# A change to a kernel

A Trainium2 kernel in raw Bass. Each change is traced through the code before it is run; then its result is given, and at the end why.

## The inputs

From the reference program:

~~~python
D_MODEL = 1024
BATCH = 1
SEQ = 512
DEPTH = 2
N_MIXERS = 2
N_CONV = (DEPTH + 1) // 2
N_ATTN = DEPTH // 2
CONV_WIDTH = 31
N_HEADS = 16
HEAD_DIM = D_MODEL // N_HEADS
BLOCK_Q = 128
PEER_HEADS = 8
PEER_DQ = 256
PEER_DQH = PEER_DQ // 2
N_KEYS = 128
N_EXPERTS = N_KEYS * N_KEYS
PEER_TOPK = 16
PEER_CHUNK = 128
ADA_CHUNKS = 6
EPS = 1e-6
kernel_name = 'hybrid_conv_stickbreak_peer_adaln'
_drawn_inputs = setup_inputs
def setup_inputs(seed: int = 0) -> dict:
    key = jax.random.key(seed)
    ks = jax.random.split(key, 24)
    D = D_MODEL
    n = jax.random.normal
    f = jnp.float32
    inv = D ** -0.5
    return {
        'x': n(ks[0], (BATCH, SEQ, D), f),
        'c': n(ks[1], (BATCH, D), f),
        'ada_w': n(ks[2], (DEPTH, D, ADA_CHUNKS * D), f) * (0.5 * inv),
        'ada_b': n(ks[3], (DEPTH, ADA_CHUNKS * D), f) * 0.01,
        'norm_mix_g': 1.0 + 0.02 * n(ks[4], (DEPTH, D), f),
        'norm_ffn_g': 1.0 + 0.02 * n(ks[5], (DEPTH, D), f),
        'cv_w_in': n(ks[6], (N_CONV, D, 2 * D), f) * inv,
        'cv_b_in': n(ks[7], (N_CONV, 2 * D), f) * 0.01,
        'cv_w_dw': n(ks[8], (N_CONV, CONV_WIDTH, D), f) * CONV_WIDTH ** -0.5,
        'cv_b_dw': n(ks[9], (N_CONV, D), f) * 0.01,
        'cv_ln_g': 1.0 + 0.02 * n(ks[10], (N_CONV, D), f),
        'cv_ln_b': n(ks[11], (N_CONV, D), f) * 0.01,
        'cv_w_out': n(ks[12], (N_CONV, D, D), f) * inv,
        'cv_b_out': n(ks[13], (N_CONV, D), f) * 0.01,
        'sb_w_qkv': n(ks[14], (N_ATTN, D, 3 * N_HEADS * HEAD_DIM), f) * inv,
        'sb_w_o': n(ks[15], (N_ATTN, N_HEADS * HEAD_DIM, D), f) * (N_HEADS * HEAD_DIM) ** -0.5,
        'pk_w_q': n(ks[16], (DEPTH, D, PEER_HEADS * PEER_DQ), f) * inv,
        'pk_keys': n(ks[17], (DEPTH, PEER_HEADS, 2, N_KEYS, PEER_DQH), f) * PEER_DQH ** -0.5,
        'pk_u': n(ks[18], (DEPTH, N_EXPERTS, D), f) * inv,
        'pk_v': n(ks[19], (DEPTH, N_EXPERTS, D), f),
        'final_g': 1.0 + 0.02 * n(ks[20], (D,), f),
    }
def setup_inputs(seed=0):
    import zlib
    import numpy as np
    out = dict(_drawn_inputs(seed))
    spreads = {}
    factors = {'norm_mix_g': 2.736,
     'cv_b_in': 4.221,
     'cv_b_dw': 3.205,
     'cv_ln_g': 2.922,
     'cv_ln_b': 4.126,
     'cv_b_out': 3.014,
     'final_g': 2.939}
    for name, (base, spread) in spreads.items():
        noise = np.random.default_rng([zlib.crc32(name.encode()), seed]).standard_normal(out[name].shape)
        drawn = base * np.exp(spread * noise) if base else spread * noise
        out[name] = __import__('jax').numpy.asarray(drawn.astype(out[name].dtype))
    for name, factor in factors.items():
        out[name] = (out[name] * factor).astype(out[name].dtype)
    return out
~~~

## The kernel

This version passes the check below. Parts that the changes do not touch are left out, as marked.

~~~python
from contextlib import ExitStack, contextmanager
import concourse.bass as bass
from concourse import mybir
F32 = mybir.dt.float32
I32 = mybir.dt.int32
U32 = mybir.dt.uint32
ALU = mybir.AluOpType
ACT = mybir.ActivationFunctionType
AX = mybir.AxisListType
P = 128
D = 1024
SEQ = 512
DEPTH = 2
KB = D // P
TILES = SEQ // P
HALF = 2 * P
WIDTH = 31
HEADS = 16
HD = D // HEADS
PAIRS = HEADS // 2
PH = 8
NK = 128
TOPK = 16
PICKS = PH * TOPK
EPS = 1e-6
LOWEST = -3.0e38
NC = 256
CHUNK = KB * NC
UR = 8
VR = 4
BATCH = 8
BATCHES = PICKS // BATCH
ROUNDS = 4
ROUND = NK // ROUNDS
GROUPS = ROUND
GROUP = HALF // GROUPS
PER_BATCH = NK // (2 * BATCHES)
EARLY = 4
COLS = {}
_at = 0
for _name, _n in (("c", KB), ("g_mix", DEPTH * KB), ("g_ffn", DEPTH * KB), ("b_in", 2 * KB), ("w_dw", KB * WIDTH),
                  ("b_dw", KB), ("ln_g", KB), ("ln_b", KB)):
    COLS[_name] = (_at, _n)
    _at += _n
N_COLS = _at
CHAIN = [("ada", 0, 0, 12), ("ada", 0, 1, 6),
# ... lines 47 to 52 left out
BASE = {}
# ... lines 54 to 57 left out
ADA_CHUNKS = 6 * D // NC
ADA_PART = ADA_CHUNKS // 2
ASIDE = 6
SH1, SC1, G1, SH2, SC2, G2 = range(0, ADA_CHUNKS, D // NC)
class Steps:
    def __init__(self, engine, sem, met):
        self.engine, self.sem, self.met, self.count, self.static = engine, sem, met, 0, 0
    def apart(self):
        self.engine.sem_inc(self.met, 1)
    def __call__(self, instruction):
        instruction.then_inc(self.sem, 1)
        self.count = self.count + 1
        self.static += 1
        self.engine.wait_ge(self.sem, self.count)
    def behind(self, instruction):
        instruction.then_inc(self.sem, 1)
        self.engine.wait_ge(self.sem, self.count)
        self.count = self.count + 1
        self.static += 1
    def free(self, instruction):
        instruction.then_inc(self.sem, 1)
        self.count = self.count + 1
        self.static += 1
    def settle(self):
        self.engine.wait_ge(self.sem, self.count)
    @contextmanager
    def loop(self, times, per):
        base, static = self.count, self.static
        with self.engine.Fori(0, times) as i:
            self.count = i * per + base
            yield i
            assert self.static - static == per, (self.static - static, per)
        self.count, self.static = base + times * per, static + times * per
assert GROUPS == ROUND and GROUP * ROUND <= 512 and BATCHES % 2 == 0
def build(nc, a, out):
    with ExitStack() as ctx:
        def sb(name, shape, dt=F32):
            return ctx.enter_context(nc.sbuf_tensor(name, shape, dt))
        def ps(name):
            return ctx.enter_context(nc.psum_tensor(name, [P, 512], F32))
        def sem(name):
            return ctx.enter_context(nc.semaphore(name))
        x = sb("x", [P, TILES, D])
        mod_rows = sb("mod_rows", [P, 3 * D])
        g1_row, sh2_row, sc2_row = (mod_rows[:, i * D:(i + 1) * D] for i in range(3))
        g2_row = sb("g2_row", [P, D])
        u_rows = sb("u_rows", [P, UR, D])
        v_rows = sb("v_rows", [P, VR, D])
        weights = sb("weights", [P, 2, CHUNK])
        h_rows = sb("h_rows", [P, 2, D])
        h_t = sb("h_t", [P, KB, HALF])
        scratch = sb("scratch", [P, 2 * D + 10 * NK])
        region = sb("region", [P, 2 * ROUND * HALF])
        cols = sb("cols", [P, N_COLS])
        mod_cols = sb("mod_cols", [P, 4, KB])
        c_act = sb("c_act", [P, KB])
        c_pad = sb("c_pad", [P, KB, 2 * ADA_CHUNKS - 1])
        ada_rows = sb("ada_rows", [ADA_CHUNKS, NC])
        ada_bias = sb("ada_bias", [ADA_CHUNKS, NC])
# ... lines 117 to 126 left out
        iota_keys = sb("iota_keys", [P, NK])
# ... lines 128 to 136 left out
        best = sb("best", [P, 2, TOPK])
        best_i = sb("best_i", [P, 2, TOPK], U32)
        place_i = sb("place_i", [P, 2, 2, TOPK], U32)
        place_f = sb("place_f", [P, 2, 2, TOPK])
        best_of = sb("best_of", [P, 2, 2, TOPK])
        pre_idx = sb("pre_idx", [P, 2, TOPK])
        best_all = sb("best_all", [P, 2, PH, TOPK])
        gate_sum = sb("gate_sum", [P, PH])
        gate_inv = sb("gate_inv", [P, PH])
        xn = scratch[:, 0:D]
        qs = scratch[:, D:2 * D].rearrange("p (s n) -> p s n", s=2)
        rankings = [scratch[:, 2 * D:], mod_rows[:, D:D + 10 * NK]]
        list_ = [r[:, 0:2 * NK].rearrange("p (c n) -> p c n", c=2) for r in rankings]
# ... lines 150 to 153 left out
        y_tmp = scratch[:, 2 * D + 512:3 * D]
        hot2 = scratch[:, 0:2 * GROUP * NK].rearrange("p (s t n) -> p s t n", s=2, t=GROUP)
        hot1 = scratch[:, 2 * GROUP * NK:2 * GROUP * (NK + ROUND)].rearrange("p (s t n) -> p s t n", s=2, t=GROUP)
        y = mod_rows[:, 0:D]
        pick_t = mod_rows[:, D:D + 3 * HALF].rearrange("p (m t) -> p m t", m=3)
        e_act = mod_rows[:, 2 * D:2 * D + 2 * HALF].rearrange("p (s t) -> p s t", s=2)
        aside = ([u_rows[:, i:i + 2, :].rearrange("p r n -> p (r n)") for i in range(0, UR, 2)] +
                 [v_rows[:, i:i + 2, :].rearrange("p r n -> p (r n)") for i in range(0, VR, 2)])[:ASIDE]
        sub_keys = u_rows[:, 0:2 * PH * NK // D, :].rearrange("p r n -> p (r n)")
        keys_t = region[:, 0:4096].rearrange("p (k t) -> p k t", k=KB)
        values = region[:, 4096:8192].rearrange("p (t n) -> p t n", t=TILES)
        q_t = region[:, 8192:10240].rearrange("p (k t) -> p k t", k=KB)
        beta = region[:, 10240:12288].rearrange("p (e t n) -> p e t n", e=2, t=2)
# ... lines 167 to 169 left out
        PAST = WIDTH - 1
        u_t = region[:, 0:KB * (PAST + HALF)].rearrange("p (k t) -> p k t", k=KB)
        c_t = region[:, 2288:4336].rearrange("p (k t) -> p k t", k=KB)
        c_sq = region[:, 4336:6384].rearrange("p (k t) -> p k t", k=KB)
        gate_sig = region[:, 6384:6896].rearrange("p (s t) -> p s t", s=2)
        ln_rstd = region[:, 6896:7152]
        b_out_row = region[:, 7168:8192]
        g_ffn_row = region[:, 15360:16384]
        final_row = region[:, 0:1024]
        gates_t = region[:, :].rearrange("p (g i t) -> p g i t", g=2, t=HALF)
        out_e = [ps(f"out_e{i}") for i in range(4)]
        acc = [ps("acc0"), ps("acc1")]
        mid = [ps("mid0"), ps("mid1")]
        zed = [out_e[0:2], out_e[2:4]]
        def col(name, i=None, n=1):
            at, size = COLS[name]
            return cols[:, at:at + size] if i is None else cols[:, bass.ds(i + at, n)]
# ... lines 187 to 207 left out
        u_used, v_used = sem("u_used"), sem("v_used")
# ... lines 209 to 211 left out
        picks_t_full, picks_t_ready, hots_ready, gates_full, gates_ready = map(
            sem, ("picks_t_full", "picks_t_ready", "hots_ready", "gates_full", "gates_ready"))
        e_dots_full, e_gelu_ready, e_act_ready, vtab_used, e_out_full = map(
            sem, ("e_dots_full", "e_gelu_ready", "e_act_ready", "vtab_used", "e_out_full"))
        act_steps, dve_steps, pool_steps = sem("act_steps"), sem("dve_steps"), sem("pool_steps")
        pool_waits_met, dve_waits_met = sem("pool_waits_met"), sem("dve_waits_met")
        out_ready, stored = sem("out_ready"), sem("stored")
        CREDIT = 2
        U_CREDIT, V_CREDIT = BATCH, BATCH
        def acc_done(stage, l, h):
            return CREDIT + BASE[stage, l, h] + {s[:3]: s[3] for s in CHAIN}[stage, l, h]
        def half_no(l, h):
            return 2 * l + h
        def norm_no(l, h, which, tt):
            return (half_no(l, h) * 2 + which) * 2 + tt
        N_NORMS = 4 * 2 * DEPTH
        PK = {(l, h): half_no(l, h) * 8 for l in range(DEPTH) for h in range(2)}
        halves = [slice(0, KB // 2), slice(KB // 2, KB)]
        block = ctx.enter_context(nc.Block())
        def dense_no(l, g, i=0):
            return (l * ROUNDS + g) * ROUND + i
        ORDER = [("ada", 0, 0), ("ada", 0, 1), ("mix", 0, 0), ("sel", 0, 0), ("ada", 1, 0), ("mix", 0, 1),
# ... lines 234 to 236 left out
        def _(sp):
# ... lines 238 to 242 left out
            def tables(l, before):
                def block_in(i, s, first):
                    n = i + dense_no(l, 0)
                    sp.wait_ge(*((acc_full, before - 1 + s) if first else (e_dots_full, n - 1)))
                    sp.dma_start(weights[:, s, 0:D], a["u_t"][bass.ds(i + l * NK, 1), :, :].rearrange("a p n -> p (a n)")
                                 ).then_inc(utab_in[s], 16)
                    if not first:
                        sp.wait_ge(vtab_used, n - 1)
                    sp.dma_start(weights[:, s, D:2 * D], a["pk_v"][bass.ds((i + l * NK) * NK, NK), :]).then_inc(vtab_in[s], 16)
                for s in range(2):
                    block_in(s, s, True)
# ... lines 254 to 260 left out
                def load(i, s, free, value):
                    if free is not None:
                        sp.wait_ge(free, value)
                    sp.dma_start(weights[:, s, :], source[bass.ds(i, 1), :, :].rearrange("a p n -> p (a n)")
                                 ).then_inc(weights_in[s], 16)
# ... lines 266 to 327 left out
            def stage_indices(q, b, par, dst):
                steps(nc.gpsimd.tensor_copy(idx_now[:, dst, par, :], pick_idx[:, q % 2, bass.ds(b * BATCH, BATCH)]))
            def u_row(q, b, par, r):
                pool.wait_ge(u_used, (b + q * BATCHES) * BATCH + (r + 1 + U_CREDIT - UR))
                steps.apart()
                nc.gpsimd.indirect_dma_start(u_rows[:, r, :], None, a["pk_u"], bass.IndirectOffsetOnAxis(
                    ap=idx_now[:, 0, par, r:r + 1], axis=0)).then_inc(u_in[r], 16)
            def v_row(q, b, par, r):
                pool.wait_ge(v_used, (b + q * BATCHES) * BATCH + (r + 1 + V_CREDIT - VR))
                steps.apart()
                nc.gpsimd.indirect_dma_start(v_rows[:, r % VR, :], None, a["pk_v"], bass.IndirectOffsetOnAxis(
                    ap=idx_now[:, 1, par, r:r + 1], axis=0)).then_inc(v_in[r % VR], 16)
            def indices(q, b, par, dst):
                pool.wait_ge(*((u_used, (b + q * BATCHES) * BATCH + (1 + U_CREDIT - BATCH)) if dst == 0 else
                               (v_used, (b + q * BATCHES) * BATCH + (1 + V_CREDIT - BATCH))))
                steps.apart()
                stage_indices(q, b, par, dst)
            def both(q, b, par, after):
                indices(q, b, par, 1)
                if after:
                    indices(*after, 1 - par, 0)
                for r in range(BATCH):
                    if after:
                        u_row(*after, 1 - par, r)
                    v_row(q, b, par, r)
# ... lines 353 to 365 left out
        def _(pe):
# ... lines 367 to 370 left out
            def chunks(stage, l, h, product):
                base = BASE[stage, l, h]
                count = {c[:3]: c[3] for c in CHAIN}[stage, l, h]
                with pe.Fori(0, count // 2) as i:
                    for s in range(2):
                        pe.wait_ge(weights_in[s], i * 16 + (base // 2 + 1) * 16)
                        pe.wait_ge(acc_free, i * 2 + (base + s + 1))
                        product(s, i).then_inc(acc_full, 1)
            def by_token(lhs):
                def product(s, i):
                    for tt in range(2):
                        for k in range(KB):
                            last = nc.tensor.matmul(acc[s][:, tt * NC:(tt + 1) * NC], lhs(k, tt),
                                                    weights[:, s, k * NC:(k + 1) * NC], start=k == 0, stop=k == KB - 1)
                    return last
                return product
            def by_channel(s, i):
                for c in range(2):
                    for k in range(KB):
                        last = nc.tensor.matmul(acc[s][:, c * HALF:(c + 1) * HALF],
                                                weights[:, s, k * NC + c * P:k * NC + (c + 1) * P], h_t[:, k, :],
                                                start=k == 0, stop=k == KB - 1)
                return last
            def norm(l, h, which):
                for tt in range(2):
                    n = norm_no(l, h, which, tt)
                    pe.wait_ge(xn_ready, n + 1)
                    if n:
                        pe.wait_ge(h_t_ready, n)
                    for g in range(2):
                        for j in range(4):
                            k = 4 * g + j
                            last = nc.tensor.transpose(mid[g][:, j * P:(j + 1) * P], xn[:, k * P:(k + 1) * P], ident[:, :])
                        last.then_inc(xn_t_full, 1)
# ... lines 405 to 429 left out
            def spread_columns(l):
                pe.wait_ge(ada_ready, l + 1)
                for c in range(2):
                    last = nc.tensor.matmul(mid[0][:, c * ADA_CHUNKS:(c + 1) * ADA_CHUNKS], ada_rows[:, c * P:(c + 1) * P],
                                            ident[0:ADA_CHUNKS, 0:ADA_CHUNKS], start=True, stop=True)
                last.then_inc(cols_full, 1)
            def spread_rows(l):
                if l:
                    pe.wait_ge(x_peer, 4 * l)
                for m, first in enumerate((G1, SH2, SC2, G2)):
                    for c in range(D // NC):
                        if m >= 2 and c % 2 == 0:
                            pe.wait_ge(rows_ready, 8 * l + 2 * (m - 2) + c // 2 + 1)
                        pick = ident[0:ADA_CHUNKS, first + c:first + c + 1].to_broadcast([ADA_CHUNKS, P])
                        last = nc.tensor.matmul(out_e[2 * (m % 2) + c // 2][:, c % 2 * NC:(c % 2 + 1) * NC], pick, ada_rows[:, :],
                                                start=True, stop=True)
                        if c % 2:
                            last.then_inc(rows_full, 1)
# ... lines 448 to 485 left out
                def keys_seen(tt):
                    return (2 * h + tt + 1) * P
                def logits(head, tt):
                    p, e = head // 2, head % 2
                    unit = (h * HEADS + head) * 2 + tt
                    if unit >= 4:
                        pe.wait_ge(sigs_ready, unit - 3)
                    nc.tensor.matmul(zed[e][tt][:, 0:keys_seen(tt)], q_t[e * HD:(e + 1) * HD, p, tt * P:(tt + 1) * P],
                                     keys_t[e * HD:(e + 1) * HD, p, 0:keys_seen(tt)], start=True, stop=True
                                     ).then_inc(z_full, 1)
# ... lines 496 to 521 left out
            def select(l, h):
# ... lines 523 to 525 left out
                def score(s, i):
                    n = i + PK[l, h]
                    pe.wait_ge(acc_free, i + (base + CREDIT + 1))
                    pe.wait_ge(scores_ready, n + 1)
                    for tt in range(2):
                        for c in range(2):
                            at = tt * 2 * NK + c * NK
                            last = nc.tensor.matmul(mid[s][:, at:at + NK], qs[:, s, c * HALF + tt * P:c * HALF + (tt + 1) * P],
                                                    sub_keys[:, bass.ds(i * (2 * NK) + c * NK, NK)], start=True, stop=True)
                    last.then_inc(scores_full, 1)
                def project(i, s):
                    pe.wait_ge(weights_in[s], i * 16 + (base // 2 + 1) * 16)
                    pe.wait_ge(acc_free, i * 2 + (base + s + 1))
                    by_channel(s, i).then_inc(acc_full, 1)
# ... lines 540 to 550 left out
            def peer(l):
# ... lines 552 to 561 left out
                for c in range(4):
                    nc.tensor.matmul(out_e[c][:, :], zero_row[0:1, :], zero_row[0:1, 0:1].to_broadcast([1, 512]), start=True, stop=False)
                def gates_group(i, s):
                    n = i * 2 + (l * ROUNDS * GROUPS + s)
                    pe.wait_ge(hots_ready, n + 1)
                    pe.wait_ge(gates_ready, n + 1)
                    for t in range(GROUP):
                        last = nc.tensor.matmul(mid[s][:, t * ROUND:(t + 1) * ROUND], hot2[:, s, t, :], hot1[:, s, t, :],
                                                start=True, stop=True)
                    last.then_inc(gates_full, 1)
                def u_block(pair, s):
                    pe.wait_ge(utab_in[s], pair * 16 + (dense_no(l, 0) // 2 + 1) * 16)
                    n = pair * 2 + (dense_no(l, 0) + s)
                    if type(n) is not int or n >= 2:
                        pe.wait_ge(e_gelu_ready, n - 1)
                    for k in range(KB):
                        last = nc.tensor.matmul(acc[s][:, 0:HALF], weights[:, s, k * P:(k + 1) * P], h_t[:, k, :],
                                                start=k == 0, stop=k == KB - 1)
                    last.then_inc(e_dots_full, 1)
                def v_block(pair, s):
                    pe.wait_ge(vtab_in[s], pair * 16 + (dense_no(l, 0) // 2 + 1) * 16)
                    pe.wait_ge(e_act_ready, pair * 2 + (dense_no(l, 0) + s + 1))
                    for tt in range(2):
                        for c in range(2):
                            last = nc.tensor.matmul(out_e[2 * tt + c][:, :], e_act[:, s, tt * P:(tt + 1) * P],
                                                    weights[:, s, D + c * 512:D + (c + 1) * 512], start=False, stop=False)
                    last.then_inc(vtab_used, 1)
                u_block(0, 0)
                with pe.Fori(0, GROUPS // 2) as i:
                    for s in range(2):
                        gates_group(i, s)
                with pe.Fori(0, (ROUNDS - 1) * ROUND // 2) as pair:
                    for s in range(2):
                        u_block(pair + s, 1 - s)
                        gates_group(pair + GROUPS // 2, s)
                        v_block(pair, s)
                with pe.Fori((ROUNDS - 1) * ROUND // 2, NK // 2 - 1) as pair:
                    for s in range(2):
                        u_block(pair + s, 1 - s)
                        v_block(pair, s)
                u_block(NK // 2 - 1, 1)
                v_block(NK // 2 - 1, 0)
# ... lines 604 to 623 left out
        def _(act):
# ... lines 625 to 628 left out
            def roots(n, t, xn_free):
                if xn_free:
                    act.wait_ge(*xn_free)
                for tt in range(2):
                    steps(nc.scalar.activation(xn[:, :], x[:, t + tt, :], ACT.Square, accum_out=sumsq[:, tt:tt + 1]))
                nc.scalar.activation(root[:, :], sumsq[:, :], ACT.Sqrt, scale=1.0 / D, bias=eps_col[:, :]).then_inc(root_ready, 1)
                act.wait_ge(rstd_ready, n + 1)
            def scaled(t):
                nc.scalar.activation(xn[:, :], x[:, t, :], ACT.Copy, scale=rstd[:, t % 2:t % 2 + 1]).then_inc(xn_ready, 1)
            def norm(l, h, which):
                if which:
# ... lines 640 to 678 left out
            def attention(h):
                base = BASE["qkv", 1, h]
                for kind in range(3):
                    with act.Fori(0, 2) as i:
                        for s in range(2):
# ... lines 684 to 689 left out
                            else:
                                to = values[:, 2 * h:2 * h + 2, bass.ds(i * (2 * NC) + s * NC, NC)]
                            nc.scalar.activation(to, two, ACT.Copy).then_inc(acc_free, 1)
                if h:
                    exps(1, 0)
                act.wait_ge(picks_ready, TILES + 2 * h)
                def sigmoids(head, e):
                    for tt in range(2):
                        n = (2 * h + tt + 1) * P
                        act.wait_ge(z_full, (head + h * HEADS) * 2 + (tt + 1))
                        for to, sign in ((stay, -1), (beta, 1)):
                            last = nc.scalar.activation(to[:, e, tt, 0:n], zed[e][tt][:, 0:n], ACT.Sigmoid, scale=sign * HD ** -0.5)
                        last.then_inc(sigs_ready, 1)
                def head_out(head, p, e, more):
                    if more:
                        sigmoids(head + 1, 1 - e)
                    for tt in range(2):
                        n = (2 * h + tt + 1) * P
                        act.wait_ge(a_t_full, (head + h * HEADS) * 2 + (tt + 1))
                        nc.scalar.activation(a_t[:, e, 0:n // P, tt * P:(tt + 1) * P],
                                             acc[tt][:, 0:n].rearrange("p (j q) -> p j q", q=P), ACT.Copy).then_inc(a_t_ready, 1)
                    act.wait_ge(o_full, head + (h * HEADS + 1))
                    nc.scalar.activation(q_t[e * HD:(e + 1) * HD, bass.ds(p, 1), :],
                                         mid[e][e * HD:(e + 1) * HD, 0:HALF].unsqueeze(1), ACT.Copy).then_inc(o_ready, 1)
                sigmoids(0, 0)
                with act.Fori(0, PAIRS - 1) as p:
# ... lines 716 to 719 left out
            def select(l, h):
# ... lines 721 to 723 left out
                def take_q(i, s):
                    act.wait_ge(acc_full, i + (base + 1))
                    nc.scalar.activation(qs[:, s, :], acc[s][:, :], ACT.Copy).then_inc(acc_free, 1)
                def take_scores(i, s):
                    act.wait_ge(scores_full, i + (PK[l, h] + 1))
                    nc.scalar.activation(scores[:, :, bass.ds(i * (2 * NK), 2 * NK)],
                                         mid[s][:, :].rearrange("p (t n) -> p t n", t=2), ACT.Copy).then_inc(scores_ready, 1)
                take_q(0, 0)
                with act.Fori(0, 3) as i:
# ... lines 733 to 739 left out
            def exps(l, h):
                for tt in range(2):
                    j = 2 * half_no(l, h) + tt
                    act.wait_ge(best_ready, j + 1)
                    nc.scalar.activation(pick_gate[:, h, tt, :], pick_gate[:, h, tt, :], ACT.Exp).then_inc(exp_ready, 1)
            def row_gelu(q, b):
                act.wait_ge(dots_ready, b + (q * BATCHES + 1))
                at = bass.ds(b * BATCH, BATCH)
                nc.scalar.activation(acts[:, at], dots[:, at], ACT.Gelu).then_inc(gelu_ready, 1)
            def peer(l):
                act.wait_ge(picks_t_full, l + 1)
                nc.scalar.activation(pick_t[:, 0:2, :].rearrange("p m t -> p (m t)"), mid[0][:, :], ACT.Copy)
                nc.scalar.activation(pick_t[:, 2, :], mid[1][:, 0:HALF], ACT.Copy).then_inc(picks_t_ready, 1)
                def take_gates(g, i, s):
                    act.wait_ge(gates_full, i * 2 + ((l * ROUNDS + g) * GROUPS + s + 1))
                    nc.scalar.activation(gates_t[:, g % 2, :, bass.ds(i * (2 * GROUP) + s * GROUP, GROUP)],
                                         mid[s][:, 0:GROUP * ROUND].rearrange("p (t i) -> p i t", t=GROUP), ACT.Copy
                                         ).then_inc(gates_ready, 1)
                with act.Fori(0, GROUPS // 2) as i:
                    for s in range(2):
                        take_gates(0, i, s)
                row_gelu(2 * l, 0)
                for g in range(ROUNDS):
                    q, first = 2 * l + g // 2, g % 2 * (BATCHES // 2)
                    if g:
                        act.wait_ge(e_act_ready, dense_no(l, g))
                    def blocks(b):
                        for n in range(PER_BATCH):
                            act.wait_ge(e_dots_full, b * PER_BATCH + (dense_no(l, g) + n + 1))
                            nc.scalar.activation(e_act[:, n % 2, :], acc[n % 2][:, 0:HALF], ACT.Gelu).then_inc(e_gelu_ready, 1)
                            if g + 1 < ROUNDS:
                                take_gates(g + 1, b * (PER_BATCH // 2) + n // 2, n % 2)
                    if g % 2 == 0:
                        with act.Fori(0, BATCHES // 2) as b:
                            blocks(b)
                            row_gelu(q, b + 1)
                    else:
                        with act.Fori(0, BATCHES // 2 - 1) as b:
                            blocks(b)
                            row_gelu(q, b + (first + 1))
                        blocks(BATCHES // 2 - 1)
                        if q % 2 == 0:
                            row_gelu(q + 1, 0)
            def final():
                for t in range(TILES):
                    act.wait_ge(x_peer, 2 * TILES - (2 if t < 2 else 0))
                    if t % 2 == 0:
                        roots((N_NORMS + t) // 2, t, (out_ready, t) if t else None)
                    else:
                        act.wait_ge(out_ready, t)
                    scaled(t)
            def ada(l):
                act.wait_ge(*((acc_full, BASE["ada", l, 1] + ADA_PART) if l else (aside_used, 1)))
                nc.scalar.activation(ada_rows[:, :], out_e[0][0:ADA_CHUNKS, 0:NC], ACT.Copy).then_inc(ada_taken, 1)
            for what, *at in ORDER:
                if what == "ada" and at[1]:
# ... lines 796 to 811 left out
        def _(dve):
# ... lines 813 to 817 left out
            def reciprocal_root(n):
                dve.wait_ge(root_ready, n + 1)
                nc.vector.reciprocal(rstd[:, :], root[:, :]).then_inc(rstd_ready, 1)
            def ada(l):
                if l == 0:
                    dve.wait_ge(c_silu_ready, 1)
                    steps(nc.vector.memset(c_pad[:, :, :], 0.0))
                    nc.vector.tensor_copy(c_pad[:, :, ADA_CHUNKS - 1:ADA_CHUNKS], c_act[:, :].unsqueeze(2)).then_inc(c_pad_ready, 1)
                dve.wait_ge(ada_taken, l + 1)
                dve.wait_ge(bias_in, 16 * (l + 1))
                tt_op(ada_rows[:, :], ada_rows[:, :], ada_bias[:, :], ALU.add).then_inc(ada_ready, 1)
            def spread_columns(l):
                dve.wait_ge(cols_full, l + 1)
                columns = mid[0][:, 0:2 * ADA_CHUNKS].rearrange("p (c m k) -> p m k c", c=2, m=6)
                for to, m in ((0, 0), (2, 3)):
                    for r in range(2):
                        steps(nc.vector.tensor_copy(mod_cols[:, to + r, :].rearrange("p (k c) -> p k c", c=2), columns[:, m + r]))
                at = l * KB
                steps(stt_op(out=mod_cols[:, 1, :], in0=mod_cols[:, 1, :], scalar=1.0, in1=col("g_mix", at, KB),
                             op0=ALU.add, op1=ALU.mult))
                stt_op(out=mod_cols[:, 3, :], in0=mod_cols[:, 3, :], scalar=1.0, in1=col("g_ffn", at, KB),
                       op0=ALU.add, op1=ALU.mult).then_inc(mod_ready, 1)
            def spread_rows(l):
                rows = [g1_row, sh2_row, sc2_row, g2_row]
                for i in range(8):
                    dve.wait_ge(rows_full, 8 * l + i + 1)
                    nc.vector.tensor_copy(rows[i // 2][:, i % 2 * 512:(i % 2 + 1) * 512], out_e[i % 4][:, :]).then_inc(rows_ready, 1)
                dve.wait_ge(rows_ready, 8 * (l + 1))
                if l == 0:
                    dve.wait_ge(b_out_in, 16)
                    steps(tt_op(b_out_row, b_out_row, g1_row, ALU.mult))
                dve.wait_ge(g_ffn_in, 16 * (l + 1))
                stt_op(out=sc2_row, in0=sc2_row, scalar=1.0, in1=g_ffn_row, op0=ALU.add, op1=ALU.mult).then_inc(rows_done, 1)
                dve.wait_ge(rows_done, l + 1)
            def norm(l, h, which):
                reciprocal_root(norm_no(l, h, which, 0) // 2)
                if which and h == 0:
                    for tt in range(2):
                        n = norm_no(l, h, which, tt)
                        dve.wait_ge(xn_ready, n + 1)
                        steps(tt_op(h_rows[:, tt, :], xn[:, :], sc2_row, ALU.mult))
                        tt_op(h_rows[:, tt, :], h_rows[:, tt, :], sh2_row, ALU.add).then_inc(h_rows_ready, 1)
            def residual(l, h):
                base = BASE["out", l, h]
                with steps.loop(2, 2) as i:
                    for s in range(2):
                        dve.wait_ge(acc_full, i * 2 + (base + s + 1))
                        at = bass.ds(i * (2 * NC) + s * NC, NC)
                        both = y_tmp[:, :].rearrange("p (t n) -> p t n", t=2)
                        steps(tt_op(both, acc[s][:, :].rearrange("p (t n) -> p t n", t=2),
                                    g1_row[:, at].unsqueeze(1).to_broadcast([P, 2, NC]), ALU.mult))
                        to = x[:, 2 * h:2 * h + 2, at]
                        tt_op(to, to, both, ALU.add).then_inc(acc_free, 1)
                        dve.wait_ge(acc_free, i * 2 + (base + CREDIT + s + 1))
# ... lines 872 to 932 left out
            def select(l, h):
# ... lines 934 to 937 left out
                    def both(step, *at):
                        for tt in range(2):
                            steps.behind(step(tt, *at))
                    def both_apart(step, *at):
                        for tt in range(2):
                            steps.apart()
                            steps.behind(step(tt, *at))
# ... lines 945 to 984 left out
                for first, heads in ((0, EARLY), (EARLY, PH - EARLY)) if h == 0 else ((0, PH),):
                    with steps.loop(heads // 2, 4 * (27 - h)) as i:
                        for n in range(2):
                            dve.wait_ge(scores_ready, i * 2 + (first + n + PK[l, h] + 1 + CREDIT))
                            rank(i * 2 + (first + n))
                    if h == 0 and first == 0:
# ... lines 991 to 1002 left out
            def u_dot(q, b, r):
                dve.wait_ge(u_in[r], (b + q * BATCHES) * 16 + 16)
                stt_op(out=u_rows[:, r, :], in0=u_rows[:, r, :], scalar=1.0, in1=h_rows[:, q % 2, :], op0=ALU.mult, op1=ALU.mult,
                       accum_out=dots[:, bass.ds(b * BATCH + r, 1)]).then_inc(u_used, 1)
            def dots_done(q, b):
                dve.wait_ge(u_used, (b + q * BATCHES) * BATCH + (BATCH + U_CREDIT))
                dve.sem_inc(dots_ready, 1)
            def weigh(q, b):
                dve.wait_ge(gelu_ready, b + (q * BATCHES + 1))
                at = bass.ds(b * BATCH, BATCH)
                tt_op(acts[:, at], acts[:, at], pick_gate[:, 0, q % 2, at], ALU.mult).then_inc(acts_ready, 1)
                dve.wait_ge(acts_ready, b + (q * BATCHES + 1))
            def v_add(q, b, r):
                n = (b + q * BATCHES) * BATCH + r
                dve.wait_ge(v_in[r % VR], (b + q * BATCHES) * (16 * BATCH // VR) + 16 * (r // VR + 1))
                dve.wait_ge(v_used, n + V_CREDIT)
                stt_op(out=y[:, :], in0=v_rows[:, r % VR, :], scalar=acts[:, bass.ds(b * BATCH + r, 1)], in1=y[:, :],
                       op0=ALU.mult, op1=ALU.add).then_inc(v_used, 1)
            def add_peer(source, t, c):
                half = slice(c * 512, (c + 1) * 512)
                steps(tt_op(y_tmp[:, :], source, g2_row[:, half], ALU.mult))
                steps(tt_op(x[:, t, half], x[:, t, half], y_tmp[:, :], ALU.add))
            def peer(l):
                dve.wait_ge(picks_t_ready, l + 1)
                def hots(g, i, s):
                    dve.wait_ge(gates_ready, i * 2 + ((l * ROUNDS + g) * GROUPS + s + 1))
                    for t in range(GROUP):
                        token = i * (2 * GROUP) + (s * GROUP + t)
                        ts_op(hot2[:, s, t, :], iota_keys[:, :], pick_t[:, 1, bass.ds(token, 1)],
                              pick_t[:, 2, bass.ds(token, 1)], ALU.is_equal, ALU.mult)
                    wide = [P, GROUP, ROUND]
                    steps(tt_op(hot1[:, s, :, :], iota_keys[:, g * ROUND:(g + 1) * ROUND].unsqueeze(1).to_broadcast(wide),
                                pick_t[:, 0, bass.ds(i * (2 * GROUP) + s * GROUP, GROUP)].unsqueeze(2).to_broadcast(wide),
                                ALU.is_equal))
                    dve.sem_inc(hots_ready, 1)
                dve.wait_ge(h_rows_ready, 2 * l + 2)
                pairs = GROUPS // 2 // BATCH
                for r in range(BATCH):
                    with steps.loop(pairs, 2) as i:
                        for s in range(2):
                            hots(0, i + r * pairs, s)
                    u_dot(2 * l, 0, r)
                dots_done(2 * l, 0)
                for g in range(ROUNDS):
                    q, first = 2 * l + g // 2, g % 2 * (BATCHES // 2)
                    if g % 2 == 0:
                        steps(nc.vector.memset(y[:, :], 0.0))
                    dve.wait_ge(gates_ready, (l * ROUNDS + g + 1) * GROUPS + CREDIT)
                    def four(b, after):
                        weigh(q, b + first)
                        for n in range(PER_BATCH):
                            dve.wait_ge(e_gelu_ready, b * PER_BATCH + (dense_no(l, g) + n + 1))
                            tt_op(e_act[:, n % 2, :], e_act[:, n % 2, :],
                                  region[:, bass.ds(b * (PER_BATCH * HALF) + (g % 2 * ROUND + n) * HALF, HALF)], ALU.mult
                                  ).then_inc(e_act_ready, 1)
                            if g + 1 < ROUNDS:
                                hots(g + 1, b * (PER_BATCH // 2) + n // 2, n % 2)
                            for r in range(n * BATCH // PER_BATCH, (n + 1) * BATCH // PER_BATCH):
                                if after:
                                    u_dot(*after, r)
                                v_add(q, b + first, r)
                        if after:
                            dots_done(*after)
                    per = PER_BATCH if g + 1 < ROUNDS else 0
                    if g % 2 == 0:
                        with steps.loop(BATCHES // 2, per) as b:
                            four(b, (q, b + 1))
                    else:
                        with steps.loop(BATCHES // 2 - 1, per) as b:
                            four(b, (q, b + (first + 1)))
                        four(BATCHES // 2 - 1, (q + 1, 0) if q % 2 == 0 else None)
                        dve.wait_ge(v_used, (q + 1) * PICKS + V_CREDIT)
                        for c in range(2):
                            add_peer(y[:, c * 512:(c + 1) * 512], q % 2, c)
                dve.sem_inc(x_peer, 2)
                dve.wait_ge(e_out_full, l + 1)
                for tt in range(2):
                    for c in range(2):
                        steps.behind(tt_op(y_tmps[:, c, :], out_e[2 * tt + c][:, :], g2_row[:, c * 512:(c + 1) * 512], ALU.mult))
                    for c in range(2):
# ... lines 1083 to 1086 left out
            def final():
                dve.wait_ge(final_in, 16)
                for t in range(TILES):
                    if t % 2 == 0:
                        reciprocal_root((N_NORMS + t) // 2)
                    dve.wait_ge(xn_ready, N_NORMS + t + 1)
                    tt_op(x[:, t, :], xn[:, :], final_row, ALU.mult).then_inc(out_ready, 1)
            for what, *at in ORDER:
                if what == "ada" and at[1]:
# ... lines 1096 to 1109 left out
def kernel(**inputs):
# ... lines 1111 to 1114 left out
    def chunked(w):
        n = w.shape[1]
        return np.ascontiguousarray(w.reshape(KB, P, n // NC, NC).transpose(2, 1, 0, 3)).reshape(n // NC, P, CHUNK)
    def column(v):
        return v.reshape(-1, P).T
# ... lines 1120 to 1137 left out
    for name, array in arrays.items():
        array = np.ascontiguousarray(array)
        feeds[f"in_{name}"] = array
        aps[name] = nc.dram_tensor(f"in_{name}", array.shape, mybir.dt.from_np(array.dtype), kind="ExternalInput").ap()
    out = nc.dram_tensor("out", (SEQ, D), F32, kind="ExternalOutput").ap()
# ... lines 1143 to 1146 left out
~~~

## The check

Each version is built for the chip and then run in the instruction-level simulator with its race detector on. The run must end, and the outputs must be finite and agree with the reference within bounds. A version can fail by a data race, a semaphore race, a deadlock, NaN or inf, wrong values, a read of memory that it has not written, or a refusal by the build. The simulator fills memory that was never written with NaN and refuses most reads of bytes that still belong to an earlier tile.

## Change 1, to the kernel above

~~~diff
--- before.py
+++ after.py
@@ -30,10 +30,12 @@
 VR = 4
 BATCH = 8
 BATCHES = PICKS // BATCH
-ROUNDS = 4
+ROUNDS = 2
 ROUND = NK // ROUNDS
-GROUPS = ROUND
-GROUP = HALF // GROUPS
+GROUP = 8
+GROUPS = HALF // GROUP
+SPARE = 2
+QUAD = 4
 PER_BATCH = NK // (2 * BATCHES)
 EARLY = 4
 COLS = {}
@@ -88,7 +90,7 @@
             yield i
             assert self.static - static == per, (self.static - static, per)
         self.count, self.static = base + times * per, static + times * per
-assert GROUPS == ROUND and GROUP * ROUND <= 512 and BATCHES % 2 == 0
+assert GROUP * ROUND <= 512 and BATCHES % 2 == 0 and SPARE * QUAD == GROUP and QUAD * ROUND == HALF
 def build(nc, a, out):
     with ExitStack() as ctx:
         def sb(name, shape, dt=F32):
@@ -107,7 +109,7 @@
         h_rows = sb("h_rows", [P, 2, D])
         h_t = sb("h_t", [P, KB, HALF])
         scratch = sb("scratch", [P, 2 * D + 10 * NK])
-        region = sb("region", [P, 2 * ROUND * HALF])
+        region = sb("region", [P, (SPARE + ROUND) * HALF])
         cols = sb("cols", [P, N_COLS])
         mod_cols = sb("mod_cols", [P, 4, KB])
         c_act = sb("c_act", [P, KB])
@@ -140,7 +142,6 @@
         place_f = sb("place_f", [P, 2, 2, TOPK])
         best_of = sb("best_of", [P, 2, 2, TOPK])
         pre_idx = sb("pre_idx", [P, 2, TOPK])
-        best_all = sb("best_all", [P, 2, PH, TOPK])
         gate_sum = sb("gate_sum", [P, PH])
         gate_inv = sb("gate_inv", [P, PH])
         xn = scratch[:, 0:D]
@@ -157,6 +158,7 @@
         y = mod_rows[:, 0:D]
         pick_t = mod_rows[:, D:D + 3 * HALF].rearrange("p (m t) -> p m t", m=3)
         e_act = mod_rows[:, 2 * D:2 * D + 2 * HALF].rearrange("p (s t) -> p s t", s=2)
+        best_all = mod_rows[:, 2 * D + 2 * HALF:2 * D + 2 * HALF + 2 * PICKS].rearrange("p (t h k) -> p t h k", t=2, h=PH)
         aside = ([u_rows[:, i:i + 2, :].rearrange("p r n -> p (r n)") for i in range(0, UR, 2)] +
                  [v_rows[:, i:i + 2, :].rearrange("p r n -> p (r n)") for i in range(0, VR, 2)])[:ASIDE]
         sub_keys = u_rows[:, 0:2 * PH * NK // D, :].rearrange("p r n -> p (r n)")
@@ -176,7 +178,8 @@
         b_out_row = region[:, 7168:8192]
         g_ffn_row = region[:, 15360:16384]
         final_row = region[:, 0:1024]
-        gates_t = region[:, :].rearrange("p (g i t) -> p g i t", g=2, t=HALF)
+        gates_0 = region[:, SPARE * HALF:].rearrange("p (i t) -> p i t", t=HALF)
+        gates_1 = region[:, 0:ROUND * HALF].rearrange("p (q i r) -> p q i r", i=ROUND, r=QUAD)
         out_e = [ps(f"out_e{i}") for i in range(4)]
         acc = [ps("acc0"), ps("acc1")]
         mid = [ps("mid0"), ps("mid1")]
@@ -590,11 +593,13 @@
                 with pe.Fori(0, GROUPS // 2) as i:
                     for s in range(2):
                         gates_group(i, s)
-                with pe.Fori(0, (ROUNDS - 1) * ROUND // 2) as pair:
-                    for s in range(2):
-                        u_block(pair + s, 1 - s)
-                        gates_group(pair + GROUPS // 2, s)
-                        v_block(pair, s)
+                with pe.Fori(0, ROUND // 4) as i:
+                    for n in range(2):
+                        u_block(i * 2 + n, 1)
+                        gates_group(i + GROUPS // 2, n)
+                        v_block(i * 2 + n, 0)
+                        u_block(i * 2 + (n + 1), 0)
+                        v_block(i * 2 + n, 1)
                 with pe.Fori((ROUNDS - 1) * ROUND // 2, NK // 2 - 1) as pair:
                     for s in range(2):
                         u_block(pair + s, 1 - s)
@@ -752,34 +757,33 @@
                 nc.scalar.activation(pick_t[:, 2, :], mid[1][:, 0:HALF], ACT.Copy).then_inc(picks_t_ready, 1)
                 def take_gates(g, i, s):
                     act.wait_ge(gates_full, i * 2 + ((l * ROUNDS + g) * GROUPS + s + 1))
-                    nc.scalar.activation(gates_t[:, g % 2, :, bass.ds(i * (2 * GROUP) + s * GROUP, GROUP)],
-                                         mid[s][:, 0:GROUP * ROUND].rearrange("p (t i) -> p i t", t=GROUP), ACT.Copy
-                                         ).then_inc(gates_ready, 1)
+                    if g == 0:
+                        nc.scalar.activation(gates_0[:, :, bass.ds(i * (2 * GROUP) + s * GROUP, GROUP)],
+                                             mid[s][:, :].rearrange("p (t i) -> p i t", t=GROUP), ACT.Copy
+                                             ).then_inc(gates_ready, 1)
+                    else:
+                        act.wait_ge(e_act_ready, i * 4 + (dense_no(l, 0) + 2 * s + 1))
+                        nc.scalar.activation(gates_1[:, bass.ds(i * (2 * SPARE) + s * SPARE, SPARE), :, :],
+                                             mid[s][:, :].rearrange("p (q r i) -> p q i r", q=SPARE, r=QUAD), ACT.Copy
+                                             ).then_inc(gates_ready, 1)
                 with act.Fori(0, GROUPS // 2) as i:
                     for s in range(2):
                         take_gates(0, i, s)
                 row_gelu(2 * l, 0)
                 for g in range(ROUNDS):
-                    q, first = 2 * l + g // 2, g % 2 * (BATCHES // 2)
-                    if g:
-                        act.wait_ge(e_act_ready, dense_no(l, g))
+                    q = 2 * l + g
                     def blocks(b):
                         for n in range(PER_BATCH):
                             act.wait_ge(e_dots_full, b * PER_BATCH + (dense_no(l, g) + n + 1))
                             nc.scalar.activation(e_act[:, n % 2, :], acc[n % 2][:, 0:HALF], ACT.Gelu).then_inc(e_gelu_ready, 1)
-                            if g + 1 < ROUNDS:
-                                take_gates(g + 1, b * (PER_BATCH // 2) + n // 2, n % 2)
-                    if g % 2 == 0:
-                        with act.Fori(0, BATCHES // 2) as b:
-                            blocks(b)
-                            row_gelu(q, b + 1)
-                    else:
-                        with act.Fori(0, BATCHES // 2 - 1) as b:
-                            blocks(b)
-                            row_gelu(q, b + (first + 1))
-                        blocks(BATCHES // 2 - 1)
-                        if q % 2 == 0:
-                            row_gelu(q + 1, 0)
+                            if g == 0 and n % 2:
+                                take_gates(1, b, n // 2)
+                    with act.Fori(0, BATCHES - 1) as b:
+                        blocks(b)
+                        row_gelu(q, b + 1)
+                    blocks(BATCHES - 1)
+                    if g == 0:
+                        row_gelu(q + 1, 0)
             def final():
                 for t in range(TILES):
                     act.wait_ge(x_peer, 2 * TILES - (2 if t < 2 else 0))
@@ -1026,15 +1030,14 @@
                 dve.wait_ge(picks_t_ready, l + 1)
                 def hots(g, i, s):
                     dve.wait_ge(gates_ready, i * 2 + ((l * ROUNDS + g) * GROUPS + s + 1))
-                    for t in range(GROUP):
-                        token = i * (2 * GROUP) + (s * GROUP + t)
-                        ts_op(hot2[:, s, t, :], iota_keys[:, :], pick_t[:, 1, bass.ds(token, 1)],
-                              pick_t[:, 2, bass.ds(token, 1)], ALU.is_equal, ALU.mult)
+                    tokens = bass.ds(i * (2 * GROUP) + s * GROUP, GROUP)
                     wide = [P, GROUP, ROUND]
+                    full = [P, GROUP, NK]
                     steps(tt_op(hot1[:, s, :, :], iota_keys[:, g * ROUND:(g + 1) * ROUND].unsqueeze(1).to_broadcast(wide),
-                                pick_t[:, 0, bass.ds(i * (2 * GROUP) + s * GROUP, GROUP)].unsqueeze(2).to_broadcast(wide),
-                                ALU.is_equal))
-                    dve.sem_inc(hots_ready, 1)
+                                pick_t[:, 0, tokens].unsqueeze(2).to_broadcast(wide), ALU.is_equal))
+                    tt_op(hot1[:, s, :, :], hot1[:, s, :, :], pick_t[:, 2, tokens].unsqueeze(2).to_broadcast(wide), ALU.mult)
+                    tt_op(hot2[:, s, :, :], iota_keys[:, :].unsqueeze(1).to_broadcast(full),
+                          pick_t[:, 1, tokens].unsqueeze(2).to_broadcast(full), ALU.is_equal).then_inc(hots_ready, 1)
                 dve.wait_ge(h_rows_ready, 2 * l + 2)
                 pairs = GROUPS // 2 // BATCH
                 for r in range(BATCH):
@@ -1044,36 +1047,35 @@
                     u_dot(2 * l, 0, r)
                 dots_done(2 * l, 0)
                 for g in range(ROUNDS):
-                    q, first = 2 * l + g // 2, g % 2 * (BATCHES // 2)
-                    if g % 2 == 0:
-                        steps(nc.vector.memset(y[:, :], 0.0))
+                    q = 2 * l + g
+                    steps(nc.vector.memset(y[:, :], 0.0))
                     dve.wait_ge(gates_ready, (l * ROUNDS + g + 1) * GROUPS + CREDIT)
                     def four(b, after):
-                        weigh(q, b + first)
+                        weigh(q, b)
                         for n in range(PER_BATCH):
+                            e_now = e_act[:, n % 2, :]
+                            if g == 0:
+                                gate = region[:, bass.ds(b * (PER_BATCH * HALF) + (SPARE + n) * HALF, HALF)]
+                            else:
+                                gate = gates_1[:, :, bass.ds(b * PER_BATCH + n, 1), :]
+                                e_now = e_now.rearrange("p (q r) -> p q r", r=QUAD).unsqueeze(2)
                             dve.wait_ge(e_gelu_ready, b * PER_BATCH + (dense_no(l, g) + n + 1))
-                            tt_op(e_act[:, n % 2, :], e_act[:, n % 2, :],
-                                  region[:, bass.ds(b * (PER_BATCH * HALF) + (g % 2 * ROUND + n) * HALF, HALF)], ALU.mult
-                                  ).then_inc(e_act_ready, 1)
-                            if g + 1 < ROUNDS:
-                                hots(g + 1, b * (PER_BATCH // 2) + n // 2, n % 2)
+                            tt_op(e_now, e_now, gate, ALU.mult).then_inc(e_act_ready, 1)
+                            if g == 0 and n % 2 == 0:
+                                hots(1, b, n // 2)
                             for r in range(n * BATCH // PER_BATCH, (n + 1) * BATCH // PER_BATCH):
                                 if after:
                                     u_dot(*after, r)
-                                v_add(q, b + first, r)
+                                v_add(q, b, r)
                         if after:
                             dots_done(*after)
-                    per = PER_BATCH if g + 1 < ROUNDS else 0
-                    if g % 2 == 0:
-                        with steps.loop(BATCHES // 2, per) as b:
-                            four(b, (q, b + 1))
-                    else:
-                        with steps.loop(BATCHES // 2 - 1, per) as b:
-                            four(b, (q, b + (first + 1)))
-                        four(BATCHES // 2 - 1, (q + 1, 0) if q % 2 == 0 else None)
-                        dve.wait_ge(v_used, (q + 1) * PICKS + V_CREDIT)
-                        for c in range(2):
-                            add_peer(y[:, c * 512:(c + 1) * 512], q % 2, c)
+                    with steps.loop(BATCHES - 1, PER_BATCH // 2 if g == 0 else 0) as b:
+                        four(b, (q, b + 1))
+                    four(BATCHES - 1, (q + 1, 0) if g == 0 else None)
+                    dve.wait_ge(v_used, (q + 1) * PICKS + V_CREDIT)
+                    dve.wait_ge(gates_ready, (l + 1) * ROUNDS * GROUPS + CREDIT)
+                    for c in range(2):
+                        add_peer(y[:, c * 512:(c + 1) * 512], g, c)
                 dve.sem_inc(x_peer, 2)
                 dve.wait_ge(e_out_full, l + 1)
                 for tt in range(2):
~~~

### Trace

1. Hunks in order.
 - Constants: ROUNDS 2, ROUND 64, GROUP 8, GROUPS 32, SPARE 2, QUAD 4.
 - The assert follows them.
 - `region` grows from 16384 to 16896 floats.
 - `best_all` loses its tensor and becomes `mod_rows` columns 2560:2816.
 - `gates_t` splits into `gates_0` (region 512:16896) and `gates_1` (region 0:16384, order q, i, r).
 - PE: the first dense loop runs 16 trips, with one gates group per two blocks.
 - ACT: `take_gates` gets two layouts and an `e_act_ready` wait; the per-round `e_act_ready` wait goes.
 - DVE: `hots` becomes three wide ops and increments on the last; the loop has two rounds of 64 blocks, and a `gates_ready` wait precedes `add_peer`.

2. Constants. GROUP*ROUND = 512, SPARE*QUAD = 8 and QUAD*ROUND = 256, so the assert holds. `dense_no(l, 0)` = l·2·64 = 128l, as it was with 4·32. PER_BATCH = 128/32 = 4 and BATCHES = 16, so 16 batches of 4 blocks make one round of 64. The GROUPS count stays 32, two rounds giving 64 gate groups per layer.

3. Space. `region` adds 2048 bytes and `best_all` gives back 1024, a growth of 1 KiB per partition. The total cannot be formed, since tensor declarations are left out.

4. `hot1` now spans scratch 2048:3072 of 3328, so it is inside. Does it collide with `y_tmp` (2560:3072)? Yes: `hot1[:, 1]` is exactly those columns. In peer, `y_tmp` is written by `add_peer` after round 0, when all `hots(1, …)` are issued. PE might still read group 31 of round 1. The added `dve.wait_ge(gates_ready, (l + 1) * ROUNDS * GROUPS + CREDIT)` demands 64 takes beyond the credit, and each take follows `gates_full` of its group, so PE has finished. That line closes it for g=0, and for g=1 no hots remain.

5. `best_all` at 2560:2816. `rankings[1]` ends at 1024+1280 = 2304, `pick_t` at 1792 and `e_act` at 2560; all are clear. `sc2_row` (2048:3072) does overlap. Its printed readers are `spread_rows`, which updates it in place, and `norm` with `which and h == 0`, both on DVE, before that layer's first select. Select already overwrites 1024:2304, which includes `sh2_row` and part of `sc2_row`, so those rows are dead by then. The next write is `spread_rows(1)`; its PE side waits `x_peer, 4 * l`, after peer(0). Shape is [P,2,8,16], 256 floats. The rank lines are left out.

6. PE order, i=0: u1, G32, v0, u2, v1; then n=1: u3, G33, v2, u4, v3. Middle i=7: u29, G46, v28, u30, v29, u31, G47, v30, u32, v31. Last i=15: u61, G62, v60, u62, v61, u63, G63, v62, u64, v63. The next loop starts at pair 32 with u65, v64, u66, v65 and ends at pair 62; then u127, v126. Nothing is skipped or repeated. Table waits take pair·16, which matches each block's slot.

7. Does ACT's Gelu into `e_act[:, m % 2]` race v_block m-2? u_m is issued after v_{m-2} in every trip above. The Trainium skill's TensorE page states matmuls start and end in program order, so `e_dots_full` for m implies v_{m-2} has read its slot. Removing the round wait on `e_act_ready` loses nothing here.

8. `gates_1` over `gates_0`. Group n (n = 2i+s) writes region 512n:512n+512. Block j of `gates_0` sits at 512+256j, so group n destroys blocks 2n-2 and 2n-1. The wait is i*4 + 2s + 1 = 2n+1 beyond the layer base, meaning blocks 0..2n have been multiplied. Group 0 hits only spare columns 0:512. Group 16 (4096·2 = 8192:8704) hits blocks 30, 31, with blocks to 32 done. Group 31 hits 60 and 61 after block 62. Blocks 62, 63 at 16384:16896 are never overwritten. One block of slack: closed.

9. Deadlock? Batch b: DVE multiplies block 4b, then `hots(1, b, 0)` waits for group 2b-2 of the round, taken by ACT in batch b-1 after block 4b-3. PE's G(2b) follows u(4b+1), which waits for its table and for gelu of 4b-1. ACT's take after gelu 4b+1 needs G(2b) and `e_act_ready` 4b+1, that is block 4b. At n=2, DVE multiplies 4b+2 and makes hots for 2b+1; PE runs G after u(4b+3), needing gelu 4b+1; ACT takes after gelu 4b+3 and needs block 4b+2. Each wait looks backwards. For b=15 the last take is group 31 after gelu 63, with G63 after u63; DVE's wait for 66+64l is met. `row_gelu(q+1, 0)` then follows dots issued inside `four(15, …)`. No cycle.

10. `hots` itself. The first op is waited by `steps`; the multiply reads it in place afterwards. Only the last op increments `hots_ready`. Does that cover the multiply? The DVE queue is strict FIFO, and the skill's VectorE page holds the next op until the pipe empties. The multiply is first of two with the same start partition, so it has finished when the hot2 op ends. Slot reuse waits `gates_ready` n+1, with credit 2: group n-2 has been taken. Step counts: prologue two per trip, matching `steps.loop(pairs, 2)`; round 0 calls at n=0 and 2, matching PER_BATCH // 2 = 2; round 1 has none, matching 0.

11. Values. The gate factor moves from hot2 to hot1; the contraction over picks yields the same product. PSUM column is t·64+i with t = 4q+r, so `(q r i) -> q i r` is right, and `gates_1[q, i, r]` holds token 4q+r. The DVE view of `e_act` as (q, r) with a unit dimension is [P,64,1,4] against [P,64,1,4]: three free dimensions, fitting the three 3-D patterns of tensor_tensor. ACT's read has three free dimensions with PSUM as source, which it may read; the fp32 output goes to SBUF. In round 0 the slice starts at (SPARE + 4b + n)·256, block 4b+n.

12. Earlier contents of region 8192:16384 are now overwritten from the start of peer. Printed users `q_t`, `beta` and `g_ffn_row` serve the mixer and `spread_rows`, which precede the selection ending in `picks_t_full`, awaited by ACT. The other direction is the DMA of `final_row` into 0:1024 and of `g_ffn_row` for layer 1: old round 3 read only the upper half, whereas round 1 now reads 0:16384 until block 127. The waits before those DMAs are left out, so this stays open.

13. `y` and x. `memset` of `y` in round 1 follows `add_peer`, whose ops are waited by `steps`; q = 2l+g keeps the tile number and `h_rows[:, q % 2]`. `add_peer(…, g, c)` writes tile 0 then 1. `x_peer` is raised after both. Closed.

14. Weighing. No printed line gives a fault. The riskiest new access is the `gates_1` write over live `gates_0`, closed by `act.wait_ge(e_act_ready, i * 4 + (dense_no(l, 0) + 2 * s + 1))`. The remaining risk lies in unprinted DMA waits for region and in tight space. The forecast is a pass.

Verdict before the run: it passes the check (chance of passing: 82 in 100).

### Result

The version passed the check. It also gave the right result on a Trainium2 chip.

## Why change 1 passed

A near version failed with a data race:

~~~text
RaceCondition: Single-core race (core 0)
WRITE(scratch) without proper synchronization with prior op READ(scratch) which is PE instruction #2479, but this WRITE is only synchronized with PE instructions through #2478.
Prior Instruction I-3931 :  PE Matmult wait:S[gates_ready]>=R[PE_tmp_3927] out=[dt.float32@mid1_set:[[512, 128], [1, 64]]] in=[dt.float32@scratch_set+2560:[[3328, 128], [1, 64]], dt.float32@scratch_set+1024:[[3328, 128], [1, 128]]] start_tensor_calc=True stop_tensor_calc=True tile_size=(128, 128) tile_position=(0, 0) 
[cut]
~~~

From that version to this one:

~~~diff
--- before.py
+++ after.py
@@ -1074,4 +1074,5 @@
                     four(BATCHES - 1, (q + 1, 0) if g == 0 else None)
                     dve.wait_ge(v_used, (q + 1) * PICKS + V_CREDIT)
+                    dve.wait_ge(gates_ready, (l + 1) * ROUNDS * GROUPS + CREDIT)
                     for c in range(2):
                         add_peer(y[:, c * 512:(c + 1) * 512], g, c)
~~~

`hot1` now spans scratch 2048:3072, and its second slot is exactly `y_tmp`, 2560:3072. In the earlier kernel ROUND was 32, so `hot1` ended at 2560 and the layout kept the two apart.

The place most easily broken is `add_peer` after the first round. Its write of `y_tmp` must follow PE's read of the last gates group, 63 of the layer (not counting the credit). PE issues u63, then that group. DVE's last `e_gelu_ready` wait covers only u63, and the last `hots` wait covers only groups through 61. The line `dve.wait_ge(gates_ready, (l + 1) * ROUNDS * GROUPS + CREDIT)` asks for all 64 takes above the credit. Each take waits for `gates_full`, which is raised on a group's last matmul.

The near version lacks that line. Its message shows a matmul reading `scratch_set+2560` and `scratch_set+1024` into `mid1`: slot 1, token 0. It says the WRITE is ordered only through PE #2478, and #2479 is the reader. The write is not named; likely it is `add_peer`'s multiply into `y_tmp`, with #2478 the end of u63.

The rule comes from the message and the code: a buffer that one engine reads and another engine overwrites needs a wait that covers the last read.

The trace in hindsight. Step 4 decided it: it found `hot1[:, 1]` equal to `y_tmp` and closed it with the added wait, which the near version's message confirms.

Step 10: "so it has finished when the hot2 op ends" does not follow from "the same start partition". The skill's VectorE page says an op that starts in the same quadrant is not held, that "A next op that is not held starts earlier", and that the DRAIN is no visibility fence. In-order completion of that pair is not stated there; the simulator accepts it, and the chip gave the right result.

Steps 5 and 12 rested partly on left-out lines, the rank code and the DMA waits for `region`. The pass settles both for the simulator.

To carry over. When a change widens a view of a shared scratch buffer, recompute its end against every other view there, and for each new overlap find a wait that covers the other engine's last read, not just the last wait already standing nearby.
